# A change to a kernel

A Trainium2 kernel in raw Bass. Each change is traced through the code before it is run; then its result is given, and at the end why.

## The inputs

From the reference program:

~~~python
D_MODEL = 1024
BATCH = 1
SEQ = 512
DEPTH = 1
DEC_BATCH = 8
DEC_SEQ = 4
PAST_LEN = 2048
PAGE_SIZE = 128
HEAD_DIM = 64
RWKV_HEADS = D_MODEL // (2 * HEAD_DIM)
C_A = RWKV_HEADS * HEAD_DIM
R_DECAY = 32
R_ICLR = 32
R_GATE = 96
RW_IN = 3 * C_A + R_DECAY + R_ICLR + R_GATE
NSA_HEADS = D_MODEL // (2 * HEAD_DIM)
NSA_KV_HEADS = 2
NSA_GROUP = NSA_HEADS // NSA_KV_HEADS
C_B = NSA_HEADS * HEAD_DIM
KV_W = 2 * NSA_KV_HEADS * HEAD_DIM
CMP_LEN = 32
CMP_STRIDE = 16
CMP_RATIO = CMP_LEN // CMP_STRIDE
CMP_HIDDEN = HEAD_DIM
SEL_BLOCK = 64
N_SEL = 16
WINDOW = 512
Q_BLOCK = 64
OFF_Q = RW_IN
OFF_KVC = OFF_Q + C_B
OFF_KVS = OFF_KVC + KV_W
OFF_KVW = OFF_KVS + KV_W
OFF_NG = OFF_KVW + KV_W
OFF_MG = OFF_NG + 3 * NSA_HEADS
N_IN = OFF_MG + 2 * D_MODEL
N_GROUPS = 4
EXPERTS_PER_GROUP = 8
N_EXPERTS = N_GROUPS * EXPERTS_PER_GROUP
TOP_K = 2
D_EXPERT = D_MODEL // 2
MOE_BLOCK = 128
RMS_EPS = 1e-6
GN_EPS = 64e-5
NEG_INF = -1e30
FORCE_SCORE = 1e6
F32 = jnp.float32
~~~

The reference program's inputs, by name, type and shape:

~~~text
x_prompt: float32 [1, 512, 1024]
x_sample: float32 [8, 4, 1024]
cache_cmp_kv: float32 [1, 160, 128, 2, 2, 64]
cache_slc_kv: float32 [1, 160, 128, 2, 2, 64]
cache_win_kv: float32 [1, 8, 512, 2, 2, 64]
state_wkv: float32 [1, 8, 8, 64, 64]
state_shift: float32 [1, 8, 1696]
page_table: int32 [8, 16]
norm1: float32 [1, 1024]
w_in: float32 [1, 1024, 5048]
mu_shift: float32 [1, 1696]
w0: float32 [1, 512]
w_decay_up: float32 [1, 32, 512]
a0: float32 [1, 512]
w_iclr_up: float32 [1, 32, 512]
w_gate_up: float32 [1, 96, 512]
k_k: float32 [1, 512]
k_a: float32 [1, 512]
r_k: float32 [1, 8, 64]
ln_x_w: float32 [1, 512]
ln_x_b: float32 [1, 512]
q_norm: float32 [1, 64]
kc_norm: float32 [1, 64]
ks_norm: float32 [1, 64]
kw_norm: float32 [1, 64]
cmp_pe_k: float32 [1, 32, 64]
cmp_w1_k: float32 [1, 32, 64, 64]
cmp_b1_k: float32 [1, 64]
cmp_w2_k: float32 [1, 64, 64]
cmp_pe_v: float32 [1, 32, 64]
cmp_w1_v: float32 [1, 32, 64, 64]
cmp_b1_v: float32 [1, 64]
cmp_w2_v: float32 [1, 64, 64]
w_branch_a: float32 [1, 512, 1024]
w_branch_b: float32 [1, 512, 1024]
w_out: float32 [1, 1024, 1024]
norm2: float32 [1, 1024]
w_route_group: float32 [1, 1024, 4]
b_route_group: float32 [1, 4]
w_route_expert: float32 [1, 1024, 32]
b_route_expert: float32 [1, 32]
w_exp_gate: float32 [1, 32, 1024, 512]
w_exp_up: float32 [1, 32, 1024, 512]
w_exp_down: float32 [1, 32, 512, 1024]
~~~

## The kernel

This version passes the check below. Parts that the changes do not touch are left out, as marked.

~~~python
from contextlib import ExitStack
import concourse.bass as bass
from concourse import mybir
import numpy as np
F32 = mybir.dt.float32
F32R = mybir.dt.float32r
I32 = mybir.dt.int32
U32 = mybir.dt.uint32
ALU = mybir.AluOpType
ACT = mybir.ActivationFunctionType
AX_X = mybir.AxisListType.X
P = 128
D = 1024
KC = D // P
TPR, NB, TS = 512, 8, 4
TSM = NB * TS
T = TPR + TSM
# ... lines 18 to 29 left out
NE, CAP = 32, 64
NOV = (2 * T - 1) // CAP
NBLK = NE + NOV
HW = D * (D // 2) // P // 2
NEG = -1e30
RMS_EPS, GN_EPS = 1e-6, 64e-5
DECAY = -float(np.exp(-0.5))
JG = 6
NGATE = 2 * JG
LATE_CONSTS = ("ident", "ones", "before", "egroup", "slotval", "outside", "iota_c")
def shape_constants():
    c = {}
    p = np.arange(P)
    c["ident"] = np.eye(P)
# ... lines 44 to 48 left out
    for name, same in (("p", np.ones((P, CH), bool)), ("s", s // TS == t // TS)):
# ... lines 50 to 60 left out
    c["seq"] = ((p % TSM)[:, None] // TS == np.arange(NB)[None, :])
# ... lines 62 to 65 left out
    nb = np.arange(TSM)
# ... lines 67 to 74 left out
    c["rowtok"] = np.concatenate([(p[:, None] < TSM) & (p[:, None] // TS == 4 * h + b4[None, :]) & (p[:, None] % TS == st[None, :]) for h in range(2)], 1)
# ... lines 76 to 81 left out
    c["iota_c"] = np.repeat(np.concatenate([np.arange(CAP), np.arange(CAP)[::-1]])[None, :], P, 0)
    c["headrow"] = np.concatenate([p[:, None] == 2 * i + p[None, :] // HD for i in range(4)], 1)
    out, at, cols = {}, 0, []
# ... lines 85 to 116 left out
def project_inputs(nc, io, PS, sem, cst, z, scr, ahead):
    with ExitStack() as ctx:
        def t(name, shape, dt=F32):
            return ctx.enter_context(nc.sbuf_tensor(name, shape, dt))
# ... lines 121 to 125 left out
        wgate = scr[:, KC * T:KC * T + 2 * D].rearrange("p (b c n) -> p b c n", b=2, c=KC)
        NW = 3
        w = t("p1_w", [P, NW, KC, 512])
        NEV = 3
# ... lines 130 to 158 left out
        normed, stored = sem("p1_normed"), [sem(f"p1_stored{i}") for i in range(NEV)]
# ... lines 160 to 178 left out
        with nc.Block() as block:
# ... lines 180 to 202 left out
            def _(pool):
                nc.gpsimd.memset(z[:, 12:14, :], 0.0).then_inc(zeroed, 1)
                n_st = [0] * NEV
                for k, (s, kind, i, rows, width) in enumerate(tok_units):
                    e = k % NEV
                    pool.wait_ge(normed, k + 1)
                    r = slice(i * P, i * P + rows)
                    if i == 4:
                        for j, (at, wd) in enumerate(quarters[kind]):
                            q = slice(TSM * j, TSM * j + TSM)
# ... lines 213 to 242 left out
            def _(pe):
                for i, (s, kind, a, m, b) in enumerate(units):
# ... lines 245 to 263 left out
                    else:
                        for c in range(KC):
                            if k == 0:
                                pe.wait_ge(h_ready, c + 1)
                            if a == 4:
                                for j, (at, wd) in enumerate(quarters[kind]):
                                    last = nc.tensor.matmul(quarter_psum(i)[TSM * j:TSM * j + TSM, 0:wd], hT[:, c, TPR:T],
# ... lines 271 to 275 left out
                    if i == 0:
# ... lines 277 to 279 left out
                        nc.tensor.matmul(PS[:, 3584:3584 + TSM], cst["ones"], sq[:, 0, 512:T],
# ... lines 281 to 327 left out
            def _(dve):
# ... lines 329 to 332 left out
                    nc.vector.tensor_scalar(xg[:, c, :], xT[:, c, :], io["P"]("norm1", c), None, ALU.mult).then_inc(xg_ready, 1)
# ... lines 334 to 338 left out
                link(nc.vector.tensor_scalar(rstd[:], PS[:, 3072:3072 + T], 1.0 / D, RMS_EPS, ALU.mult, ALU.add))
# ... lines 340 to 354 left out
                for i, (s, kind, a, m, b) in enumerate(units):
# ... lines 356 to 375 left out
                    link(nc.vector.tensor_tensor(v, v, ms.unsqueeze(2).to_broadcast([n, nh, HD]), ALU.mult))
                    nc.vector.tensor_tensor(v, v, gains[rows, g, :].unsqueeze(1).to_broadcast([n, nh, HD]),
                                            ALU.mult).then_inc(normed, 1)
# ... lines 379 to 385 left out
def rwkv(nc, io, PS, sem, cst, z, hold, table, scr, ahead, low):
    Pm = io["P"]
    with ExitStack() as ctx:
        def t(name, shape, dt=F32):
            return ctx.enter_context(nc.sbuf_tensor(name, shape, dt))
# ... lines 391 to 414 left out
        wgate = scr[:, KC * T:KC * T + 2 * D].rearrange("p (b c n) -> p b c n", b=2, c=KC)
        gate = scr[:, KC * T + 2 * D:KC * T + 2 * D + 2 * T].rearrange("p (b t) -> p b t", b=2)
# ... lines 417 to 434 left out
        S = t("r_S", [P, 4, HD])
# ... lines 436 to 449 left out
        x_mm, x_out = (sem("r_xa_mm"), sem("r_xb_mm")), (sem("r_xa_out"), sem("r_xb_out"))
# ... lines 451 to 482 left out
        psX = [PS[:, o:o + 128].rearrange("p (a s) -> p a s", a=4) for o in (1280, 1792)]
# ... lines 484 to 524 left out
        with nc.Block() as block:
# ... lines 526 to 581 left out
            def _(pool):
# ... lines 583 to 591 left out
                link(G_.tensor_copy(SAT[:, :, 0, TSM:CH], v_[:, :, TPR:T]))
# ... lines 593 to 597 left out
                for at, end, n in ((0, TPR, CH), (TPR, T, TS)):
                    for c in range(4):
                        l3 = L[:, c, at:end].rearrange("p (c s) -> p c s", s=n)
                        link(G_.tensor_tensor(lw[:, c, at:end].rearrange("p (c s) -> p c s", s=n),
                                              l3[:, :, n - 1:n].to_broadcast([P, (end - at) // n, n]), l3, ALU.subtract))
# ... lines 603 to 611 left out
                for c in range(LAST - 1):
                    if c == LAST - 2:
                        pool.wait_ge(sat_mm, 1)
                        pool.wait_ge(exps, 5)
                        link(G_.tensor_tensor(S0, S0, wc[:, :, 8:16].unsqueeze(3).to_broadcast([P, 4, NB, HD]), ALU.mult))
                        pool.sem_inc(s0_decayed, 1)
                    pool.wait_ge(rs_ready, c + 1)
                    G_.tensor_tensor(Yt[:, c], Yt[:, c], st2[:, 4 * c:4 * c + 4].unsqueeze(2).to_broadcast([P, 4, HD]),
                                     ALU.mult).then_inc(gn_pool, 1)
            @block.vector
            def _(dve):
                link = Chain(dve, dchain)
                V = nc.vector
                def bc(ap, shape):
                    return ap.to_broadcast(shape)
# ... lines 627 to 786 left out
                for pr in range(4):
                    dve.wait_ge(sf_mm, pr + 1)
                    V.tensor_tensor(S0[:, pr], S0[:, pr], psF[pr].rearrange("p (b i) -> p b i", b=NB), ALU.add).then_inc(sf_out, 1)
                    if pr == 2:
                        dve.wait_ge(back_mm, 9)
                        finish(slice(TPR, T), psBackS[:, :, 0:TSM])
            @block.scalar
            def _(act):
# ... lines 795 to 831 left out
                def level(c, l):
                    k = late(l)
                    act.wait_ge(x_mm[k], steps(c, l))
                    A(parity(X[:, :, xl(l)], l, 0), packed(psX[k], l), ACT.Copy).then_inc(x_out[k], 1)
# ... lines 836 to 839 left out
                for c in range(-2, NCH):
# ... lines 841 to 851 left out
                    if early == 0:
                        act.wait_ge(s_init, 1)
                        act.wait_ge(sat_mm, 1)
                        A(SAT[:, :, :, 0:TSM], psSAT[:, :, :, 0:TSM], ACT.Copy).then_inc(sat_out, 1)
# ... lines 856 to 875 left out
            def _(pe):
# ... lines 877 to 950 left out
                def token_major(c, k3):
# ... lines 952 to 955 left out
                    for pr in range(4):
                        for h in halves:
                            if c == LAST and k3 == 1:
                                for at, src in ((h.start, BD), (h.start + TSM, KD)):
                                    last = M(psTok[at:at + TSM, 1, pr], src[h, pr, TPR:T], cst["eye2"][h, :], start=True, stop=True)
# ... lines 961 to 964 left out
                def level_x(c, l):
# ... lines 966 to 972 left out
                    for pr in range(4):
                        for h in halves:
                            last = M(packed(psX[late(l)][h, pr], l), NT[c % 2][h, pr, l], parity(TB[c % 3][h, pr, 0], l, 0),
                                     start=True, stop=True)
                    last.then_inc(x_mm[late(l)], 1)
# ... lines 978 to 1130 left out
    rows = raw[NRAW - 1].rearrange("p a k t -> p (a k t)")
    return (rows[:, 0:2048].rearrange("p (i m g d) -> p i m g d", i=4, m=4, g=2),
            rows[:, 2048:3072].rearrange("p (b i n) -> p b i n", b=2, i=4), rows[:, 3072:4096].rearrange("p (b i n) -> p b i n", b=2, i=4))
def compress(nc, io, PS, sem, cst, hold, table, kcT_p, vc_p, kcT_s, vc_s, raw, gate_p, ahead, qk, sorted_rows, Ec, pcT):
    with ExitStack() as ctx:
        def t(name, shape, dt=F32):
            return ctx.enter_context(nc.sbuf_tensor(name, shape, dt))
# ... lines 1138 to 1155 left out
        normed, kT_mm, kT_out, dchain = sem("c_normed"), sem("c_kT_mm"), sem("c_kT_out"), sem("c_dchain")
# ... lines 1157 to 1188 left out
        with nc.Block() as block:
            @block.sync
            def _(sp):
# ... lines 1192 to 1199 left out
                for br, src in enumerate((io["kvs"], io["kvw"])):
                    rr = src[0:TPR, :].rearrange("(i p) n -> p i n", p=P)
                    sp.dma_start(krow[:, br], rr[:, :, 0:P]).then_inc(ahead_in, 16)
                    sp.dma_start(vrow[:, br], rr[:, :, P:256]).then_inc(ahead_in, 16)
# ... lines 1204 to 1211 left out
            def _(pe):
                M = nc.tensor.matmul
                for kv in range(2):
                    for i in range(4):
                        last = nc.tensor.transpose(PS[:, kv * 512 + i * P:kv * 512 + i * P + P],
                                                   rows_of(ahead[i // 2])[:, i % 2, kv * P:kv * P + P], cst["ident"])
# ... lines 1218 to 1220 left out
                def turn_queries():
                    pe.wait_ge(q_in, 16 * 8)
                    for m in (2, 3, 0, 1):
# ... lines 1224 to 1227 left out
                        for i in range(4):
                            last = nc.tensor.transpose(rows_ps(m)[:, i * P:i * P + P], qrow[:, i, m].rearrange("p g d -> p (g d)"),
                                                       cst["ident"])
# ... lines 1231 to 1240 left out
                def turn_keys(br):
                    pe.wait_ge(ahead_in, 16 * 5)
                    pe.wait_ge(rows_out, 4 + br)
                    for i in range(4):
                        last = nc.tensor.transpose(rows_ps(4 + br)[:, i * P:i * P + P], krow[:, br, i], cst["ident"])
                    last.then_inc(k_mm, 1)
                def turn_compressed(i):
# ... lines 1248 to 1252 left out
                    for g in range(2):
                        for m in range(4):
                            o = 512 * g + m * P
                            last = nc.tensor.transpose(psCT(i)[:, o:o + P], Ec[:, g, 4 * i + m, :], cst["ident"])
# ... lines 1257 to 1286 left out
                def turn(r):
                    nk = length(r)
                    pe.wait_ge(normed, r + 1)
                    if r == 0:
                        for g in range(2):
                            last = nc.tensor.transpose(PS[:, 1536 + g * 32:1536 + g * 32 + nk],
                                                       kdup[0:nk, g].rearrange("p a d -> p (a d)"), cst["ident"][0:nk, 0:nk])
                    else:
                        pe.wait_ge(kT_out, r)
                        for b in range(2):
                            last = nc.tensor.transpose(PS[:, 1536 + b * P:1536 + b * P + nk], kraw[0:nk, b, 0, :],
                                                       cst["ident"][0:nk, 0:nk])
# ... lines 1299 to 1372 left out
            def _(dve):
# ... lines 1374 to 1386 left out
                def normalise(r):
# ... lines 1388 to 1404 left out
                    link(V.tensor_tensor(k, k, s3.unsqueeze(3).to_broadcast([nk, nb, 2, HD]), ALU.mult))
                    gb = gain[0:nk].unsqueeze(1).unsqueeze(1).to_broadcast([nk, nb, 2, HD])
# ... lines 1407 to 1413 left out
                    dve.sem_inc(normed, 1)
# ... lines 1415 to 1425 left out
                def compressed_weights():
                    neg = cst["cmpneg_p"].rearrange("p (i n) -> p i n", i=4).unsqueeze(2).to_broadcast([P, 4, 4, NKC_P])
# ... lines 1428 to 1432 left out
                    V.tensor_tensor(Ec[:], Ec[:], cm[:].unsqueeze(3).to_broadcast([P, 2, 16, NKC_P]), ALU.subtract
# ... lines 1434 to 1442 left out
                    V.tensor_tensor(Ec[:], Ec[:], cs[:].unsqueeze(3).to_broadcast([P, 2, 16, NKC_P]), ALU.mult
# ... lines 1444 to 1448 left out
                    link(V.tensor_tensor(bias[half[kv], 0:1], hidden_ps(0, 0)[half[kv], NKC_P:NKC_P + 1], io["P"](name)[half[kv]],
                                         ALU.add))
# ... lines 1451 to 1465 left out
def prompt_attention(nc, io, PS, sem, cst, vc_p, table, kv, wkv, raw, gate, qk, pT, pcT, E3):
    with ExitStack() as ctx:
        def t(name, shape, dt=F32):
            return ctx.enter_context(nc.sbuf_tensor(name, shape, dt))
# ... lines 1470 to 1491 left out
        with nc.Block() as block:
# ... lines 1493 to 1509 left out
            def _(pe):
# ... lines 1511 to 1520 left out
                def turn(k):
                    i, br, m = units[k]
                    pe.wait_ge(scaled, k + 1)
                    for g in range(2):
                        if k:
                            pe.wait_ge(turn_out[g], k)
                        for j in range(i + 1):
                            last = X(psP(g)[:, j * P:j * P + P], E[k % NBUF][:, g, j * P:j * P + P], cst["ident"])
# ... lines 1529 to 1560 left out
            def _(dve):
                link = Chain(dve, dchain)
                V = nc.vector
                def mask(k):
# ... lines 1565 to 1568 left out
                    link(V.tensor_tensor(last, last, cst["tri"].unsqueeze(1).to_broadcast([P, 2, P]), ALU.add))
# ... lines 1570 to 1593 left out
            def _(pool):
                for k in range(N):
# ... lines 1596 to 1598 left out
                    nc.gpsimd.tensor_tensor(e, e, co[:, k % NBUF, :].unsqueeze(2).to_broadcast([P, 2, n]), ALU.mult
# ... lines 1600 to 1632 left out
def sample_tiles(nc, ctx, raw):
    def t(name, shape, dt=F32):
        return ctx.enter_context(nc.sbuf_tensor(name, shape, dt))
    late = t("s_kv", [P, 3, NPAGES, 2, PAGE])
    return dict(kv=[raw[NRAW - 1]] + [late[:, b] for b in range(3)], qrow=t("s_qrow", [TSM, 512]), nrow=t("s_nrow", [TSM, 2, 256]),
                gate=t("s_gate", [TSM, 24]), Q=t("s_Q", [P, NB, 32]), nT=t("s_nT", [P, 2, TSM]), gr=t("s_gr", [P, 24]),
                g3=t("s_g3", [P, 3]), Es=t("s_Es", [P, PAST + TSM]), Ew=t("s_Ew", [P, 512 + TSM]), Ec=t("s_Ec", [P, 128]),
                mx=t("s_mx", [P, 3]), sm=t("s_sm", [P, 3]), pT=t("s_pT", [P, 20, P]), nTp=t("s_nTp", [TSM, 2, P]),
                pcT=t("s_pcT", [P, P]), imp0=t("s_imp0", [P, NSB]), imp=t("s_imp", [P, NSB]), top=t("s_top", [P, 8]),
                ot=t("s_ot", [P, P]), o64=t("s_o64", [P, HD]), obT=t("s_obT", [P, 4, TSM]))
def attend_and_merge(nc, block, io, PS, sem, cst, kcT_s, vc_s, table, kv_first, wkv, sa, wk, x1, first, big, second, xe,
                     slots, toks, late, w_in, routed):
    with ExitStack() as ctx:
        def t(name, shape, dt=F32, c=ctx):
            return c.enter_context(nc.sbuf_tensor(name, shape, dt))
# ... lines 1648 to 1656 left out
        wb = xe[:, 0:8 * NWB * P].rearrange("p (j k c n) -> p j k c n", j=NWB, k=2, c=4)
# ... lines 1658 to 1660 left out
        n2 = t("m_n2", [P, D])
# ... lines 1662 to 1665 left out
        xT = cst[:][:, NLATE:NLATE + 2 * D].rearrange("p (b c t) -> p b c t", b=2, c=KC)
# ... lines 1667 to 1671 left out
        t2, is_row, hot = t("m_t2", [P, 2, NE]), t("m_is_row", [P, 2, 2 * CAP]), t("m_hot", [P, 2, NE])
        empty = t("m_empty", [CAP, NE])
        hot0, slot0 = t("m_hot0", [P, 5, CAP]), t("m_slot0", [P, 2])
        pair0 = t("m_pair0", [P, 2, CAP])
        hot0_ready = sem("m_hot0_ready")
        h2_samples = xe[0:TSM, 0:D]
        def normed(p):
            return h2_samples if p == 0 else h2[:, p % 4]
        rr, ef, tot, ge, dd = late_parts(late)
# ... lines 1681 to 1687 left out
        h2_ready, h2_stored, first_stored = sem("m_h2_ready"), routed["h2_stored"], routed["first_stored"]
        lg_mm, lg_out = sem("m_lg_mm"), sem("m_lg_out")
        oh_ready, rank_mm, hot_ready, table_mm = sem("m_oh_ready"), sem("m_rank_mm"), sem("m_hot_ready"), sem("m_table_mm")
        xe_zeroed = sem("m_xe_zeroed")
        toks_ready = routed["toks_ready"]
        dchain = sem("m_dchain")
        rows = [min(P, T - i * P) for i in range(5)]
        order = (4, 0, 1, 2, 3)
# ... lines 1696 to 1739 left out
        def logits_ps(p):
            return PS[0:rows[order[p]], 3072 + 512 * (p % 2):3072 + 512 * (p % 2) + 36]
        osm, osm_out = sg[0:TSM].rearrange("p a b n -> p (a b n)")[:, 0:D], sem("m_osm_out")
        @block.sync
        def _(sp):
# ... lines 1745 to 1776 left out
            for p in range(4):
                i = order[p]
                sp.wait_ge(h2_ready, p + 1)
                sp.dma_start(io["h2_dram"][i * P:i * P + rows[i], :], normed(p)[0:rows[i]]
# ... lines 1781 to 1784 left out
        def _(pool):
# ... lines 1786 to 1794 left out
            nc.gpsimd.memset(xe[0:CAP, :], 0.0).then_inc(xe_zeroed, 1)
            pool.wait_ge(xe_zeroed, 1)
        @block.tensor
        def _(pe):
# ... lines 1799 to 1823 left out
            def small(hf):
                M(PS[:, GATEC[hf]:GATEC[hf] + 24], cst["rowtok"][0:TSM, hf * P:hf * P + P], gate[:], start=True, stop=True)
# ... lines 1826 to 1836 left out
            def turn_cmp(hf):
                pe.wait_ge(pc_ready, hf + 1)
                X(PS[0:NKC_S, PCC[hf]:PCC[hf] + P], Ec[:, 0:NKC_S], cst["ident"]).then_inc(pc_mm, 1)
# ... lines 1840 to 1845 left out
            def turn_rows(hf):
                pe.wait_ge(e_out, hf + 1)
                k = 0
                for rnd, n in enumerate(turns[hf]):
# ... lines 1850 to 1853 left out
                    for j in range(n):
                        if rnd == len(turns[hf]) - 1:
                            src, w = ((Es, PAST), (Ew, 512))[j]
                            last = X(PS[0:TSM, o + j * P:o + j * P + P], src[:, w:w + TSM], cst["ident"])
                        else:
                            src = Es[:, k * P:k * P + P] if k < 16 else Ew[:, (k - 16) * P:(k - 15) * P]
                            last = X(PS[:, o + j * P:o + j * P + P], src, cst["ident"])
# ... lines 1861 to 1879 left out
            def turn_back(hf):
                pe.wait_ge(o_out, hf + 1)
                X(PS[0:HD, BACK[hf]:BACK[hf] + P], o64[:], cst["ident"]).then_inc(back_mm, 1)
            id32 = cst["ident"][0:TSM, 0:TSM]
# ... lines 1884 to 1902 left out
            pe.wait_ge(back_out, 1)
            small(1)
            pe.wait_ge(pages, 16 * 24)
            pe.wait_ge(pages_pool, 16 * 24)
            pe.wait_ge(pages_act, 16 * NPAGES)
            for c in range(4):
                if c >= 2:
                    pe.wait_ge(score_out, c - 1)
                at = 2560 - 512 * (c % 2)
                for b, r, q in tiles(1):
                    last = M(PS[r, at:at + 512], q, kvs[1][b][:, 4 * c:4 * c + 4, 0, :], start=True, stop=True)
                last.then_inc(score_mm, 1)
                if c == 1:
                    turn_cmp(1)
                if c == 2:
                    importance(1)
            unit(0)
            unit(1)
            pe.wait_ge(win_in, 64)
            pe.wait_ge(score_out, 4)
            window_scores(1)
            unit(2)
            unit(3)
            unit(4)
            turn_rows(1)
            values(1)
            unit(5)
            turn_back(1)
            for u in range(JG, 2 * KC):
                unit(u)
            pe.wait_ge(merged, 2 * KC)
            pe.wait_ge(wo_in, 32)
            pe.wait_ge(wr_ready, 1)
            def project_samples():
                for c in range(KC):
                    for j in range(4):
                        last = M(PS[TSM * j:TSM * j + TSM, 3584:3840], mT[:, c, TPR:T],
                                 wo[j // 2][:, c, 256 * (j % 2):256 * (j % 2) + 256], start=(c == 0), stop=(c == KC - 1))
                last.then_inc(out_mm, 1)
            def project(i, hf, cs):
                n = 2 * i + hf
                if n >= 2 and cs[0] == 0:
                    pe.wait_ge(x1_ready, n)
                for c in cs:
                    last = M(PS[0:rows[i], 512 * (n % 2):512 * (n % 2) + 512], mT[:, c, i * P:i * P + rows[i]],
                             wo[hf][:, c, :], start=(c == 0), stop=(c == KC - 1))
                if cs[-1] == KC - 1:
                    last.then_inc(out_mm, 1)
            def turn(p, h):
                i = order[p]
                pe.wait_ge(x1_ready, 2 * p + h if p else 1)
                if p:
                    pe.wait_ge(turn_out, 2 * (p - 1) + h + 1)
                for c in range(4 * h, 4 * h + 4):
                    last = nc.tensor.transpose(PS[:, 2048 + c * P:2048 + c * P + rows[i]],
                                               x1[0:rows[i], i, c * P:c * P + P], cst["ident"][0:rows[i], 0:rows[i]])
                last.then_inc(turn_mm, 1)
            def logits(p):
                i = order[p]
                if p == 1:
                    pe.wait_ge(osm_out, 4)
                if p >= 2:
                    pe.wait_ge(lg_out, p - 1)
                for c in range(KC):
                    if c % 4 == 0:
                        pe.wait_ge(turn_out, 2 * p + c // 4 + 1)
                    last = M(logits_ps(p), xT[:, p % 2, c, 0:rows[i]], wr[:, c, :], start=(c == 0), stop=(c == KC - 1))
                last.then_inc(lg_mm, 1)
            def rank(p):
                pe.wait_ge(oh_ready, p + 1)
                last = M(PS[:, 1024:1024 + NE], cst["before"], ohs[:], start=True, stop=(p == 0))
                if p:
                    last = M(PS[:, 1024:1024 + NE], cst["ones"], cum[:, p - 1], start=False, stop=True)
                last.then_inc(rank_mm, 1)
            def table(p):
                pe.wait_ge(hot_ready, p + 1)
                if p == 0:
                    M(PS[0:CAP, 1536:1536 + NE], cst["ident"][:, 0:CAP], cst["ident"][:, CAP:CAP + NE], start=True, stop=False)
                for k in range(2):
                    for odd in range(2):
# ... lines 1983 to 1988 stand in the diff
            turn(0, 1)
            project(0, 0, range(4, 8))
            logits(0)
            project(0, 1, range(0, 4))
            turn(1, 0)
            project(0, 1, range(4, 8))
            rank(0)
            for q in (2, 3, 4):
                i = order[q]
                project(i, 0, range(0, 2))
                turn(q - 1, 1)
                project(i, 0, range(2, 4))
                logits(q - 1)
                if q == 2:
                    table(0)
                project(i, 0, range(4, 8))
                project(i, 1, range(0, 4))
                rank(q - 1)
                project(i, 1, range(4, 6))
                turn(q, 0)
                project(i, 1, range(6, 8))
# ... lines 2010 to 2025 stand in the diff
            def cmp_exp(hf):
                act.wait_ge(cexp_in, hf + 1)
                A(Ec[:, 0:NKC_S], Ec[:, 0:NKC_S], ACT.Exp, bias=mx[:, 0:1], scale=0.125,
                  accum_out=sm[:, 0:1]).then_inc(cexp_out, 1)
            def row_exp(hf):
                act.wait_ge(e_in, hf + 1)
                A(Es[:], Es[:], ACT.Exp, bias=mx[:, 1:2], scale=0.125, accum_out=sm[:, 1:2])
                A(Ew[:], Ew[:], ACT.Exp, bias=mx[:, 2:3], scale=0.125, accum_out=sm[:, 2:3]).then_inc(e_out, 1)
            load_pages(act, table, page_at, io["slc_pool"], 1, pages_act, (1,), (0, 1))
            cmp_exp(0)
            load_pages(act, table, page_at, io["slc_pool"], 1, pages_act, (1,), (1, 2))
            row_exp(0)
            load_pages(act, table, page_at, io["slc_pool"], 1, pages_act, (1,), (2, 4))
            act.wait_ge(o_mm, 1)
            act.dma_start(oT[:, 0, :, 0:TH], io["oa_dram"][:, :, 0:TH]).then_inc(o_in[0], 16)
            act.dma_start(oT[:, 1, :, 0:TH], io["ob_dram"][:, :, 0:TH]).then_inc(o_in[1], 16)
            load_branch(act, 0)
            cmp_exp(1)
            for c in range(4):
                act.wait_ge(score_mm, c + 1)
                at = 2560 - 512 * (c % 2)
                A(Es[:, 512 * c:512 * c + 512], PS[:, at:at + 512], ACT.Copy).then_inc(score_out, 1)
            row_exp(1)
            for u in range(NEARLY, 2 * KC):
                n = u % 2
                act.wait_ge(gates_mm, u + 1)
                if u >= NEARLY + 2:
                    act.wait_ge(merged, u - 1)
                A(sg[:, n], gate_ps(u), ACT.Sigmoid).then_inc(sig_out, 1)
            act.wait_ge(out_mm, 1)
            for j in range(4):
                A(osm[:, 256 * j:256 * j + 256], PS[TSM * j:TSM * j + TSM, 3584:3840], ACT.Copy).then_inc(osm_out, 1)
            def turned(p, h):
                r = rows[order[p]]
                act.wait_ge(turn_mm, 2 * p + h + 1)
                if p >= 2:
                    act.wait_ge(lg_mm, p - 1)
                A(xT[:, p % 2, 4 * h:4 * h + 4, 0:r],
                  PS[:, 2048 + 512 * h:2560 + 512 * h].rearrange("p (c t) -> p c t", c=4)[:, :, 0:r], ACT.Copy).then_inc(turn_out, 1)
            def square(p, h):
                i = order[p]
                r = rows[i]
                act.wait_ge(x1_ready, 2 * p + h if p else 1)
                if p:
                    act.wait_ge(sq_out, 2 * p + h - 1)
                A(trash[0:r, 512 * h:512 * h + 512], x1[0:r, i, 512 * h:512 * h + 512], ACT.Square, accum_out=sq[0:r, p, h:h + 1]).then_inc(sq_out, 1)
            def root(p):
                act.wait_ge(root_in, p + 1)
                A(ss[:, p:p + 1], ss[:, p:p + 1], ACT.Sqrt).then_inc(root_out, 1)
            def scale(p):
                r = rows[order[p]]
                act.wait_ge(rstd_ready, p + 1)
                act.wait_ge(xn_ready, 2 * p + 2)
                A(normed(p)[0:r], normed(p)[0:r], ACT.Copy, scale=ss[0:r, p:p + 1]).then_inc(h2_ready, 1)
            square(0, 0)
            square(0, 1)
            root(0)
            turned(0, 0)
            turned(0, 1)
            scale(0)
            turned(1, 0)
            square(1, 0)
            for q in (2, 3, 4, 5):
                turned(q - 1, 1)
                square(q - 1, 1)
                root(q - 1)
                scale(q - 1)
                if q < 5:
                    turned(q, 0)
                    square(q, 0)
            act.wait_ge(h2_ready, 5)
            act.dma_start(io["h2_dram"][3 * P:4 * P, :], h2[:, 0]).then_inc(h2_stored, 16)
        @block.vector
        def _(dve):
            link = Chain(dve, dchain)
            V = nc.vector
            def merge_unit(u):
                n, j = units[u]
                if u < NEARLY:
# ... lines 2105 to 2120 left out
            def window_rows(hf):
                new = cst["new_s"][:, hf * TSM:hf * TSM + TSM]
# ... lines 2123 to 2125 left out
                link(V.tensor_tensor(Ew[:, 512:512 + TSM], PS[:, WNEWC[hf]:WNEWC[hf] + TSM], new, ALU.add))
# ... lines 2127 to 2148 left out
            def score_rows(hf):
                new = cst["new_s"][:, hf * TSM:hf * TSM + TSM]
# ... lines 2151 to 2154 left out
                link(V.tensor_tensor(Es[:, 0:PAST].rearrange("p (j t) -> p j t", t=HD),
                                     (Es if hf else PS)[:, 0:PAST].rearrange("p (j t) -> p j t", t=HD),
                                     imp[:, 0:NSB - 1].unsqueeze(2).to_broadcast([P, NSB - 1, HD]), ALU.add))
                link(V.tensor_tensor(Es[:, PAST:PAST + TSM], PS[:, NEWC[hf]:NEWC[hf] + TSM], new, ALU.add))
# ... lines 2159 to 2162 left out
            def rows_turned(hf):
                k = 0
                for rnd, n in enumerate(turns[hf]):
                    dve.wait_ge(turn1_mm, rounds_before[hf] + rnd + 1)
                    o = turn_at(hf, rnd)
                    if rnd == len(turns[hf]) - 1:
                        link(V.tensor_copy(nTp[:], PS[0:TSM, o:o + 2 * P].rearrange("p (k r) -> p k r", k=2)))
# ... lines 2170 to 2208 left out
            gated_rows(0)
            rows_back(0)
            cmp_rows(1)
            cmp_weights(1)
            blocks_chosen(1)
            merge_unit(0)
            merge_unit(1)
            window_rows(1)
            score_rows(1)
            merge_unit(2)
            merge_unit(3)
            merge_unit(4)
            rows_turned(1)
            gated_rows(1)
            rows_back(1)
            link(V.tensor_copy(oT[:, 1, :, TPR:T], obT[:]))
            dve.sem_inc(samples_in, 1)
            merge_unit(5)
            for u in range(JG, 2 * KC):
                merge_unit(u)
                if u == NEARLY + 2:
                    dve.wait_ge(small_in, 16 * 8)
                    link(V.memset(ss[:], 1.0))
                    link(V.memset(sq[:], 1.0))
                    link(V.memset(gl[:], NEG))
                    link(V.memset(lg[:], 0.0))
                    link(V.memset(cum[:, 0], 0.0))
                    V.tensor_tensor(wr[:], wr[:], io["P"]("norm2", 0, KC).unsqueeze(2).to_broadcast([P, KC, 36]),
                                    ALU.mult).then_inc(wr_ready, 1)
            def samples():
                dve.wait_ge(osm_out, 4)
                V.tensor_tensor(x1[0:TSM, 4, :], x1[0:TSM, 4, :], osm[:], ALU.add).then_inc(x1_ready, 1)
                dve.wait_ge(x1_ready, 1)
                dve.wait_ge(xe_zeroed, 1)
                V.tensor_tensor(h2_samples, x1[0:TSM, 4, :], n2[0:TSM, :], ALU.mult).then_inc(xn_ready, 2)
            def half(p, hf):
                i = order[p]
                n = 2 * i + hf
                dve.wait_ge(out_mm, n + 2)
                cols = slice(512 * hf, 512 * hf + 512)
                xs = x1[:, i, cols]
                V.tensor_tensor(xs, xs, PS[:, 512 * (n % 2):512 * (n % 2) + 512], ALU.add).then_inc(x1_ready, 1)
                dve.wait_ge(x1_ready, 2 * p + hf)
                V.tensor_tensor(h2[:, p % 4, cols], xs, n2[:, cols], ALU.mult).then_inc(xn_ready, 1)
            def stats(p):
                dve.wait_ge(sq_out, 2 * p + 2)
                link(V.tensor_tensor(ss[:, p:p + 1], sq[:, p, 0:1], sq[:, p, 1:2], ALU.add))
                link(V.tensor_scalar(ss[:, p:p + 1], ss[:, p:p + 1], 1.0 / D, RMS_EPS, ALU.mult, ALU.add))
                dve.sem_inc(root_in, 1)
                dve.wait_ge(root_out, p + 1)
                link(V.reciprocal(ss[:, p:p + 1], ss[:, p:p + 1]))
                dve.sem_inc(rstd_ready, 1)
            def choose(p):
                i = order[p]
                r = rows[i]
                dve.wait_ge(lg_mm, p + 1)
                link(V.scalar_tensor_tensor(out=lg[0:r, i, :], in0=logits_ps(p), scalar=ss[0:r, p:p + 1], in1=br[0:r, :],
                                            op0=ALU.mult, op1=ALU.add))
                dve.sem_inc(lg_out, 1)
                link(V.tensor_copy(gl[:, 0:4], lg[:, i, 0:4]))
                link(V.max(g8[:], gl[:]))
                link(V.max_index(gi[:], g8[:], gl[:]))
                link(V.tensor_copy(gf[:], gi[:, 0:1]))
                link(V.tensor_scalar(em[:], cst["egroup"], gf[:, 0:1], NEG, ALU.not_equal, ALU.mult))
                link(V.tensor_tensor(em[:], em[:], lg[:, i, 4:36], ALU.add))
                link(V.max(e8[:], em[:]))
                link(V.max_index(ei[:], e8[:], em[:]))
                link(V.tensor_copy(ef[:, i], ei[:, 0:2]))
                if i == 4:
                    link(V.tensor_scalar(ef[:, 4], ef[:, 4], cst["outside"], None, ALU.add))
                if p:
                    dve.wait_ge(rank_mm, p)
                    dve.wait_ge(table_mm, p)
                link(V.tensor_tensor(oh[:], cst["iota_c"][:, 0:NE].unsqueeze(1).to_broadcast([P, 2, NE]),
                                     ef[:, i].unsqueeze(2).to_broadcast([P, 2, NE]), ALU.is_equal))
                link(V.tensor_tensor(ohs[:], oh[:, 0], oh[:, 1], ALU.add))
                dve.sem_inc(oh_ready, 1)
                link(V.tensor_tensor(cum[:, p], cum[:, p - 1], ohs[:], ALU.add) if p else V.tensor_copy(cum[:, 0], ohs[:]))
                sv = cst["slotval"].rearrange("p (k i) -> p k i", k=2)[:, :, i:i + 1]
# ... lines 2288 to 2306 stand in the diff
            choose(0)
            half(1, 1)
            place(0)
            for q in (2, 3, 4):
                stats(q - 1)
                choose(q - 1)
                half(q, 0)
                place(q - 1)
                half(q, 1)
            stats(4)
            choose(4)
            place(4)
            link(V.tensor_copy(tot[:], cum[:, 4]))
            dve.wait_ge(table_mm, 5)
            link(V.tensor_scalar(empty[:], PS[0:CAP, 1536:1536 + NE], 0.5, float(1 << 20), ALU.is_lt, ALU.mult))
            link(V.scalar_tensor_tensor(out=slots[:, 0:NE], in0=PS[0:CAP, 1536:1536 + NE], scalar=-1.0, in1=empty[:],
                                        op0=ALU.add, op1=ALU.add))
            link(V.tensor_scalar(toks[:, 0:NE], slots[:, 0:NE], 1, None, ALU.arith_shift_right))
            dve.sem_inc(toks_ready, 1)
def expert_set(big):
    return [big[:, 2 * HW * m:2 * HW * (m + 1)] for m in range(3)]
def late_parts(late):
    return (late[:, 0:10].rearrange("p (i k) -> p i k", k=2), late[:, 10:20].rearrange("p (i k) -> p i k", k=2),
            late[:, 20:52], late[:, 52:72].rearrange("p (i g) -> p i g", g=4), late[:, 72:77].unsqueeze(2))
def expert_matrix(io, m, e):
    src = io[("w_exp_gate", "w_exp_up", "w_exp_down")[m]]
    return src[bass.ds(e, 1)].rearrange("a (p c) n -> p (a c n)", p=P)
def experts(nc, block, io, PS, sem, cst, wk, x1, first, big, second, xe_all, slots, toks, ids, late, w_in, routed):
    with ExitStack() as ctx:
        def t(name, shape, dt=F32):
            return ctx.enter_context(nc.sbuf_tensor(name, shape, dt))
        DE = D // 2
        FC = DE // P
        NS = 3
        w = [[m[:] for m in first], expert_set(big), [m[:] for m in second]]
        NX = 3
        xe = xe_all[0:CAP].rearrange("p (b n) -> p b n", b=NX)
        xs = t("e_xs", [P, 2, KC, CAP])
        hs = big[:, 6 * HW:6 * HW + FC * CAP].rearrange("p (c t) -> p c t", c=FC)
        g = t("e_g", [CAP, 2, DE])
        ye_all = t("e_ye", [P, 2, D])
        ye = ye_all[0:CAP]
        gi, si = (big[0:CAP, 6 * HW + FC * CAP + i:6 * HW + FC * CAP + i + 1].bitcast(I32) for i in range(2))
        x_in, y_stored = [sem(f"e_x_in{i}") for i in range(NX)], [sem("e_y_st0"), sem("e_y_st1")]
        x_mm, x_out, gu_mm, silu_out = routed["x_mm"], sem("e_x_out"), sem("e_gu_mm"), sem("e_silu_out")
        h_out, h_mm, hs_out, y_mm = sem("e_h_out"), sem("e_h_mm"), sem("e_hs_out"), sem("e_y_mm")
        y_out, idx_ready, paced, pe_paced = sem("e_y_out"), sem("e_idx_ready"), sem("e_paced"), sem("e_pe_paced")
        exp_out, oh_ready, sum_mm, hot_ready, table_mm, tables = (sem("e_exp_out"), sem("e_oh_ready"), sem("e_sum_mm"),
                                                                  sem("e_hot_ready"), sem("e_table_mm"), sem("e_tables"))
        dchain = sem("e_dchain")
        rr, ef, tot, ge, dd = late_parts(late)
        taken = [0]
        scratch = cst[:][:, NLATE:NCST - NLATE_HELD]
        def part(*shape, dt=F32):
            n = int(np.prod(shape))
            taken[0] += n
            ap = scratch[:, taken[0] - n:taken[0]]
            names = " ".join("abc"[:len(shape)])
            ap = ap if dt == F32 else ap.bitcast(dt)
            return ap.rearrange(f"p ({names}) -> p {names}", **dict(zip("abc", shape)))
        kki, kkf, row, blk, gs = part(10, dt=I32), part(10), part(10), part(10), part(5)
        cnti, nov, inc, exc = part(NE, dt=I32), part(NE), part(NE), part(NE)
        oh, t2 = part(10, NE), part(10, NE)
        is_row, is_blk = part(10, CAP), part(10, NOV)
        ov = scratch[:, taken[0] - 10 * (2 * NE + CAP + NOV):][:, 0:NOV * NE].rearrange("p (a b) -> p a b", b=NE)
        ovs, empty = part(NOV), part(NOV)[0:CAP]
        psTot, psTab = PS[:, 3072:3072 + NE], PS[0:CAP, 3584:3584 + NOV]
        y2 = [w[2][i // 2][:, 2 * D * (i % 2):2 * D * (i % 2) + 2 * D].rearrange("p (k n) -> p k n", k=2) for i in range(5)]
        row_in, added, out_st = [sem(f"e_row_in{i}") for i in range(5)], sem("e_added"), sem("e_out_st")
        rows_done = sem("e_rows_done")
        tiles = (4, 0, 1, 2, 3)
        LAST = NE - 6
        rows = [min(P, T - i * P) for i in range(5)]
        top, low = slice(0, CAP), slice(CAP, 2 * CAP)
        psX = PS[:, 0:512].rearrange("p (c t) -> p c t", c=KC)
        psG, psU = PS[top, 512:1024], PS[low, 1024:1536]
        psH = PS[:, 1536:1536 + FC * CAP].rearrange("p (c t) -> p c t", c=FC)
        psY = (PS[top, 2048:2560], PS[low, 2560:3072])
        def loads_of(n, s):
            return 16 * (n // NS + 1)
# ... lines 2387 to 2397 left out
        def _(sp):
            sp.wait_ge(routed["h2_stored"], 16 * 4)
            sp.dma_start(w[2][1], expert_matrix(io, 1, 2)).then_inc(w_in[2][1], 16)
            sp.wait_ge(x_mm, 1)
# ... lines 2402 to 2422 left out
        def _(pool):
            def gather(b, rows):
                pool.indirect_dma_start(xe[:, b, :], None, io["h2_dram"], bass.IndirectOffsetOnAxis(ap=rows, axis=0),
# ... lines 2426 to 2429 left out
            pool.wait_ge(routed["first_stored"], 16)
            pool.wait_ge(routed["h2_stored"], 16 * 4)
            pool.wait_ge(routed["toks_ready"], 1)
            for n in range(1, NX):
                gather(n, toks[:, n:n + 1])
            for n in range(2):
                pool.wait_ge(x_mm, n + 1)
                gather(n, toks[:, n + NX:n + NX + 1])
            for n in range(NE):
                ahead = n + 2 + NX
                if ahead < NE:
                    pool.wait_ge(x_mm, n + 3)
# ... lines 2442 to 2460 left out
        def _(pe):
            M, X = nc.tensor.matmul, nc.tensor.transpose
            def rows_in(n, i, arrivals):
# ... lines 2464 to 2466 left out
                for c in range(KC):
                    last = X(psX[:, c, :], xe[:, i, c:D:KC], cst["ident"][0:CAP, 0:CAP])
                last.then_inc(x_mm, 1)
# ... lines 2470 to 2479 left out
            def hidden(n, b):
# ... lines 2481 to 2483 left out
                for c in range(FC):
                    last = X(psH[:, c, :], g[:, b, c:DE:FC], cst["ident"][0:CAP, 0:CAP])
                last.then_inc(h_mm, 1)
            def down(n, s, arrivals):
# ... lines 2488 to 2490 left out
                for c in range(FC):
                    for hf, ps in enumerate(psY):
                        last = M(ps, hs[:, c, :], w[s][2][:, c * D + hf * DE:c * D + hf * DE + DE],
# ... lines 2494 to 2525 left out
        def _(act):
            A = nc.scalar.activation
            def rows_out(n, b):
                act.wait_ge(x_mm, n + 1)
                A(xs[:, b], psX, ACT.Copy).then_inc(x_out, 1)
# ... lines 2531 to 2533 left out
            def y_high(n, b):
                act.wait_ge(y_mm, 2 * n + 2)
                A(ye[:, b, DE:D], psY[1], ACT.Copy).then_inc(y_out, 1)
            act.wait_ge(routed["toks_ready"], 1)
# ... lines 2538 to 2560 left out
        def _(dve):
# ... lines 2562 to 2572 left out
            ie = cst["iota_c"][:, 0:NE].unsqueeze(1).to_broadcast([P, 10, NE])
            flat = rr.rearrange("p i k -> p (i k)")
            def counts():
                link(V.tensor_copy(kki, flat))
                link(V.tensor_scalar(kki, kki, CAP.bit_length() - 1, None, ALU.arith_shift_right))
                link(V.tensor_copy(kkf, kki))
                link(V.scalar_tensor_tensor(out=row, in0=kkf, scalar=-float(CAP), in1=flat, op0=ALU.mult, op1=ALU.add))
                link(V.tensor_tensor(oh, ie, ef.rearrange("p i k -> p (i k)").unsqueeze(2).to_broadcast([P, 10, NE]), ALU.is_equal))
                dve.wait_ge(sum_mm, 1)
                link(V.tensor_scalar(cnti, psTot, float(CAP - 1), None, ALU.add))
                link(V.tensor_scalar(cnti, cnti, CAP.bit_length() - 1, None, ALU.arith_shift_right))
# ... lines 2584 to 2587 left out
                link(V.tensor_tensor(t2, oh, exc.unsqueeze(1).to_broadcast([P, 10, NE]), ALU.mult))
# ... lines 2589 to 2592 left out
            def one_hots():
                link(V.tensor_tensor(is_row, cst["iota_c"][:, 0:CAP].unsqueeze(1).to_broadcast([P, 10, CAP]),
                                     row.unsqueeze(2).to_broadcast([P, 10, CAP]), ALU.is_equal))
                link(V.tensor_tensor(is_blk, cst["iota_c"][:, 0:NOV].unsqueeze(1).to_broadcast([P, 10, NOV]),
                                     blk.unsqueeze(2).to_broadcast([P, 10, NOV]), ALU.is_equal))
                blk4 = is_blk.rearrange("p (i k) o -> p i k o", k=2)
                for k in range(2):
                    link(V.tensor_tensor(blk4[:, :, k], blk4[:, :, k],
                                         cst["slotval"][:, 5 * k:5 * k + 5].unsqueeze(2).to_broadcast([P, 5, NOV]), ALU.mult))
                dve.sem_inc(hot_ready, 1)
            def overflow_tables():
                dve.wait_ge(table_mm, 1)
                link(V.tensor_scalar(empty, psTab, 0.5, float(1 << 20), ALU.is_lt, ALU.mult))
                link(V.scalar_tensor_tensor(out=slots[:, NE:NBLK], in0=psTab, scalar=-1.0, in1=empty, op0=ALU.add, op1=ALU.add))
                link(V.tensor_scalar(toks[:, NE:NBLK], slots[:, NE:NBLK], 1, None, ALU.arith_shift_right))
                link(V.tensor_tensor(ov, inc.unsqueeze(1).to_broadcast([P, NOV, NE]),
                                     cst["iota_c"][:, 0:NOV].unsqueeze(2).to_broadcast([P, NOV, NE]), ALU.is_le))
                link(V.reduce_sum(ovs, ov, AX_X))
                link(V.tensor_scalar(ovs, ovs, float(NE - 1), None, ALU.min))
# ... lines 2612 to 2654 left out
def tail(nc, io, PS, sem, cst, kcT_s, vc_s, table, kv, wkv, sa, wk, x1, first, big, second, xe, slots, toks, ids, late):
    w_in = [[sem(f"w_in{s}_{m}") for m in range(3)] for s in range(3)]
    routed = {k: sem("t_" + k) for k in ("toks_ready", "h2_stored", "first_stored", "x_mm")}
    with nc.Block() as block:
        attend_and_merge(nc, block, io, PS, sem, cst, kcT_s, vc_s, table, kv, wkv, sa, wk, x1, first, big, second, xe,
                         slots, toks, late, w_in, routed)
        experts(nc, block, io, PS, sem, cst, wk, x1, first, big, second, xe, slots, toks, ids, late, w_in, routed)
def build(nc, io):
    with ExitStack() as ctx:
# ... lines 2664 to 2671 left out
        PS = ctx.enter_context(nc.psum_tensor("PS", [P, 4096], F32))
        cst_t = ctx.enter_context(nc.sbuf_tensor("cst", [P, NCST], F32))
# ... lines 2674 to 2680 left out
        cst = Consts()
        io["par_sb"] = par
        io["P"] = lambda name, c=0, n=1: par[:, PAR_AT[name][0] + c:PAR_AT[name][0] + c + n]
        with ExitStack() as c2:
# ... lines 2685 to 2693 left out
            with nc.sbuf_tensor("scr", [P, 7680], F32) as scr, nc.sbuf_tensor("z", [P, 14, TP], F32) as z:
# ... lines 2695 to 2701 left out
            with nc.sbuf_tensor("qk", [P, 6, TPR], F32) as qk, nc.sbuf_tensor("sorted", [P, 4 * NPAGES * 2 * PAGE], F32) as rows:
# ... lines 2703 to 2710 left out
        xe = ctx.enter_context(nc.sbuf_tensor("xe", [P, 3 * D], F32))
# ... lines 2712 to 2714 left out
        x1 = ctx.enter_context(nc.sbuf_tensor("x1", [P, 5, D], F32))
        slots, toks = (ctx.enter_context(nc.sbuf_tensor(n, [CAP, NBLK], I32)) for n in ("slots", "toks"))
        ids = ctx.enter_context(nc.sbuf_tensor("ids", [P, NBLK + 1], I32))
        late = cst[:][:, NCST - NLATE_HELD:NCST]
        stage(tail, cst, kcT_s, vc_s, table, kv, wkv, sa, wk, x1, first, big, second, xe, slots, toks, ids, late)
# ... lines 2720 to 2735 left out
def kernel(**inputs):
# ... lines 2737 to 2750 left out
    tokens = np.concatenate([w["x_prompt"].reshape(TPR, D), w["x_sample"].reshape(TSM, D)], 0)
# ... lines 2752 to 2773 left out
    take("y", (T, D))
# ... lines 2775 to 2781 left out
    scratch("h2_dram", (T, D))
    scratch("y2_dram", (2 * T, D))
    scratch("slots_dram", (CAP * NBLK, 1), I32)
    scratch("ids_dram", (1, NBLK + 1), I32)
    scratch("x1_dram", (P, 5, D))
# ... lines 2787 to 2799 left out
    give("w_out", w["w_out"].reshape(KC, P, 2, D // 2).transpose(2, 1, 0, 3))
    give("norm2_rows", np.broadcast_to(w["norm2"][None], (P, D)))
# ... lines 2802 to 2815 left out
    return (o["y"][0:TPR].reshape(1, TPR, D), o["y"][TPR:].reshape(NB, TS, D), cp, sp, wp, wkv_p, sh[None, 0:1],
            cs, ss, o["win_s"].reshape(1, NB, 512, 2, 2, HD), wkv_s, sh[None, 1:])
~~~

## The check

Each version is built for the chip and then run in the instruction-level simulator with its race detector on. The run must end, and the outputs must be finite and agree with the reference within bounds. A version can fail by a data race, a semaphore race, a deadlock, NaN or inf, wrong values, a read of memory that it has not written, or a refusal by the build. The simulator fills memory that was never written with NaN and refuses most reads of bytes that still belong to an earlier tile. The race detector takes semaphore waits and drains, with what follows from them, as order. Queue order serves between TensorE's matmuls and transposes, except in the row-tile case below; on another engine it does not order a compute instruction's write after an earlier compute instruction's read, whatever the distance. It also counts as data races, when nothing orders them, two engines on one PSUM bank and 32-partition quadrant, reads included; two matmuls from different row tiles of one tiling mode into one bank and quadrant; and two Pool instructions in which different Q7 cores both read or both write the same 16 partitions, the cores being counted from each operand's start partition. A wait on an engine's compute instruction covers its earlier compute instructions. Most reads of SBUF or PSUM bytes last written under another tensor's name are refused, padding included.

## Change 1, to the kernel above

~~~diff
--- before.py
+++ after.py
@@ -1983,6 +1983,18 @@
                         last = M(PS[0:CAP, 1536 + odd:1536 + NE:2], is_row[:, k, odd * CAP:odd * CAP + CAP], hot[:, k, odd:NE:2],
                                  start=False, stop=(p == 4 and k == 1 and odd == 1))
                 last.then_inc(table_mm, 1)
+            def first_rows(p):
+                i = order[p]
+                pe.wait_ge(h2_ready, p + 1)
+                pe.wait_ge(hot0_ready, p + 1)
+                if p == 0:
+                    pe.wait_ge(xe_zeroed, 1)
+                    M(PS[:, 0:KC * CAP], cst["ident"][TSM:CAP, :], xe[TSM:CAP, 0:KC * CAP], start=True, stop=False)
+                for c in range(KC):
+                    last = M(PS[:, c * CAP:c * CAP + CAP], normed(p)[0:rows[i], c:D:KC], hot0[0:rows[i], i, :],
+                             start=False, stop=(p == 4 and c == KC - 1))
+                if p == 4:
+                    last.then_inc(routed["x_mm"], 1)
             project_samples()
             project(0, 0, range(0, 4))
             turn(0, 0)
@@ -2010,16 +2022,13 @@
                 table(q - 1)
             turn(4, 1)
             logits(4)
+            first_rows(0)
+            first_rows(1)
             rank(4)
+            first_rows(2)
             table(4)
-            pe.wait_ge(h2_ready, 5)
-            pe.wait_ge(hot0_ready, 5)
-            psX = PS[:, 0:512].rearrange("p (c t) -> p c t", c=KC)
-            for c in range(KC):
-                for p in range(5):
-                    i = order[p]
-                    last = M(psX[:, c, :], normed(p)[0:rows[i], c:D:KC], hot0[0:rows[i], i, :], start=(p == 0), stop=(p == 4))
-            last.then_inc(routed["x_mm"], 1)
+            first_rows(3)
+            first_rows(4)
         @block.scalar
         def _(act):
             A = nc.scalar.activation
@@ -2288,19 +2297,25 @@
                 link(V.tensor_tensor(hot[:], oh[:], sv.to_broadcast([P, 2, NE]), ALU.mult))
                 link(V.tensor_tensor(ge[:, i], gl[:, 0:4], g8[:, 0:1].to_broadcast([P, 4]), ALU.subtract))
                 link(V.tensor_tensor(dd[:, i], e8[:, 1:2], e8[:, 0:1], ALU.subtract))
+            def first_rows(p):
+                i = order[p]
+                link(V.scalar_tensor_tensor(out=slot0[:], in0=ef[:, i], scalar=float(4 * T), in1=rr[:, i], op0=ALU.mult, op1=ALU.add))
+                link(V.tensor_tensor(pair0[:], cst["iota_c"][:, 0:CAP].unsqueeze(1).to_broadcast([P, 2, CAP]),
+                                     slot0[:].unsqueeze(2).to_broadcast([P, 2, CAP]), ALU.is_equal))
+                link(V.tensor_tensor(hot0[:, i], pair0[:, 0], pair0[:, 1], ALU.add))
+                dve.sem_inc(hot0_ready, 1)
             def place(p):
                 i = order[p]
                 dve.wait_ge(rank_mm, p + 1)
                 link(V.tensor_tensor(t2[:], oh[:], PS[:, 1024:1024 + NE].unsqueeze(1).to_broadcast([P, 2, NE]), ALU.mult))
                 link(V.reduce_sum(rr[:, i], t2[:], AX_X))
+                if p == 4:
+                    first_rows(p)
                 link(V.tensor_tensor(is_row[:], cst["iota_c"].unsqueeze(1).to_broadcast([P, 2, 2 * CAP]),
                                      rr[:, i].unsqueeze(2).to_broadcast([P, 2, 2 * CAP]), ALU.is_equal))
                 dve.sem_inc(hot_ready, 1)
-                link(V.scalar_tensor_tensor(out=slot0[:], in0=ef[:, i], scalar=float(4 * T), in1=rr[:, i], op0=ALU.mult, op1=ALU.add))
-                link(V.tensor_tensor(pair0[:], cst["iota_c"][:, 0:CAP].unsqueeze(1).to_broadcast([P, 2, CAP]),
-                                     slot0[:].unsqueeze(2).to_broadcast([P, 2, CAP]), ALU.is_equal))
-                link(V.tensor_tensor(hot0[:, i], pair0[:, 0], pair0[:, 1], ALU.add))
-                dve.sem_inc(hot0_ready, 1)
+                if p < 4:
+                    first_rows(p)
             samples()
             stats(0)
             half(1, 0)
~~~

### Trace

1. The hunks in order.
 - PE, new `first_rows(p)`: waits on `h2_ready`, `hot0_ready` and `xe_zeroed`. At p=0 it runs one matmul over PS columns 0:512 (bank 0) with `start=True`. Every p then gets KC=8 matmuls into 64-column pieces of bank 0 with `start=False`, and p=4 increments `x_mm`.
 - PE tail: the c-outer, p-inner loop and its two waits for 5 go. The five calls stand around `rank(4)` and `table(4)`.
 - DVE: the `slot0`/`pair0`/`hot0` lines become `first_rows(p)`. It is called before `is_row` at p=4 and after `hot_ready` for p<4.

2. Can the PE waits be met? After `logits(4)`, `first_rows(0)` needs `h2_ready` 1 and `hot0_ready` 1, which come from ACT `scale(0)` and DVE `place(0)`. `first_rows(1)` needs 2 and 2, from `scale(1)` and `place(1)`. `rank(4)` needs `oh_ready` 5 from `choose(4)`, which itself waits `rank_mm` 4, `table_mm` 4 and `lg_mm` 5, all issued earlier on PE. `first_rows(2)` needs 3 and 3. `table(4)` needs `hot_ready` 5, which `place(4)` gives after `rank_mm` 5. `first_rows(3)` needs 4 and 4, and `first_rows(4)` needs 5 and 5. `scale(4)` depends on `root(4)` and `xn_ready` 10, neither of which hangs on the moved matmuls. No cycle forms.

3. Is `hot0_ready` still counted in tile order? For p=0..3 it is raised at the end of `place(p)`, and for p=4 before `hot_ready`. One DVE queue gives 1..5 in p order, and each write goes through `link`. `slot0[:]` reads `rr[:, i]`, written by the linked `reduce_sum` just above in `place(4)`. `is_row` reads `rr` only. The order closes.

4. Is bank 0 free of the projection when the zero matmul comes? `project(i, 0, ...)` uses n=2i, so bank 0; the last is i=3, n=6. DVE `half(4, 0)` reads it and raises `x1_ready` to 8, and `half(4, 1)` raises it to 9. PE `turn(4, 1)` waits `x1_ready` for 2·4+1=9, ahead of `first_rows(0)`. That wait replaces the cover the removed `h2_ready` 5 gave. `rank` writes column 1024 (bank 2), `table` column 1536 (bank 3), and the turns use banks 4 and 5, so none touches bank 0.

5. What are the operands of the zero matmul? `M(PS[:, 0:KC * CAP], cst["ident"][TSM:CAP, :], xe[TSM:CAP, 0:KC * CAP], start=True, stop=False)`: TSM=32, CAP=64, so the stationary operand is partitions 32–63 × 128 columns and the moving one is partitions 32–63 × 512. The output is 128 partitions × 512 fp32, exactly one bank. The bytes come from `memset(xe[0:CAP, :], 0.0).then_inc(xe_zeroed, 1)`, and PE waits `xe_zeroed` 1. DVE's `h2_samples` writes `xe[0:TSM, 0:D]`, partitions 0–31 only, so rows 32–63 stay zero. The product is finite zero.

6. Do gathers overwrite `xe` columns 0:512 too early? `gather(n, ...)` for n=1,2 goes to buffers at columns 1024 and up. The gather into buffer 0 waits `x_mm` 1, raised by the last matmul. That ordering holds.

7. Are the accumulate bits right? The Trainium skill's PSUM page says a first matmul clears the bits over its bank and quadrants and sets those it writes. The zero matmul covers all 512 columns and all four quadrants, so the eight interleaved column groups add onto zero. In value terms, with the writes landing in issue order, the sums equal the old ones. `normed(4)` is `h2[:, 0]` and `normed(0)` lies in `xe`, so no tile is overwritten between its use and another's.

8. Which row tiles do the first writes come from? The zero matmul has K=32 starting at partition 32, so a 32-row tile at row 32. The next instruction is `first_rows(0)`, c=0: i=order[0]=4, `rows[4]` = min(128, 544−512) = 32. Its operands are `normed(0)[0:32, 0:1024:8]`, that is `xe` partitions 0–31 × 128 columns, and `hot0[0:32, 4, :]`, partitions 0–31. So K=32 starting at partition 0: the 32-row tile at row 0. M is 128 in both, so both use the same mode, 32 rows by 128 columns, in different row tiles.

9. Do they meet in PSUM? The zero matmul writes bank 0, all quadrants, columns 0:512. c=0 writes `PS[:, 0:64]`, the same bank, quadrants and bytes; c=1..7 write the rest, to column 511. Is there an order between them? The three waits all stand before the zero matmul. After it the `for c in range(KC)` loop issues at once; `M(...)` there carries no increment and PE waits on nothing. Queue order is the only order. The TensorE page describes tiles in distinct row groups running concurrently, a few ns apart, and the PSUM page says two TensorE writes from different row tiles of one mode into one bank and quadrant collide. The check names exactly that pair as a data race, and says queue order does not serve across row tiles.

10. Did the old loop have such a pair? It ran p=0 with K=32 at partition 0 and then K=128 at partition 0, never a 32-row tile at row 32. The later new pairs, K=32 at row 0 then K=128, are also of different modes. Only the zero matmul, placed at rows 32–63 to avoid the sample rows, makes the clash.

11. Could something else separate them? `first_rows(0)` is the first call, and `M` gets no semaphore argument at the zero matmul. The definition of `M` in this block is left out; its other uses show a plain matmul that returns an instruction, with waits written outside it.

12. Weighing: semaphores, `xe` lifetime, bank reuse against DVE and the arithmetic all hold. The one fault is the unordered pair zero matmul (row tile 32) and c=0 matmul (row tile 0) in bank 0, met on every schedule since they are adjacent in the queue. The forecast is a data race reported on PSUM bank 0.

Verdict before the run: it fails with a data race (chance of passing: 8 in 100).

### Result

The version failed with a data race.

~~~text
PsumBankConflict: PSUM bank conflict (core 0): PE WRITE(PS) and the earlier PE WRITE(PS) both use PSUM bank 0, partitions 0-31, and nothing orders them: the earlier instruction is PE instruction #4443 and engine PE is only synchronized with PE instructions through #4434. PSUM collision: two Tensor Engine matmuls from different row tiles (stationary operands at SBUF partitions 32 and 0, tiling mode 32x128) write the same PSUM bank quadrant (partitions 0-127 and 0-127) without ordering. The PE array runs different row tiles of one tiling mode concurrently; on trn2 this is NRT error 1004 (PSUM_COLLISION) at 4 or more fp32 columns per matmul and silently wrong sums at 1-2 columns.
Prior Instruction I-10895 :  PE Matmult wait:S[m_xe_zeroed]>=1 out=[dt.float32@PS_set:[[4096, 128], [1, 512]]] in=[dt.float32@xe_set+98304:[[3072, 32], [1, 512]], dt.float32@cst_set+97600:[[3050, 32], [1, 128]]] start_tensor_calc=True stop_tensor_calc=False tile_size=(32, 128) tile_position=(32, 0) 
Current Instruction I-10896 :  PE Matmult out=[dt.float32@PS_set:[[4096, 128], [1, 64]]] in=[dt.float32@m_hot0_set+256:[[320, 32], [1, 64]], dt.float32@xe_set:[[3072, 32], [8, 128]]] start_tensor_calc=False stop_tensor_calc=False tile_size=(32, 128) tile_position=(0, 0) 
~~~

## Trying a fix

Steps 8 and 9 found this. I-10895 is the zero matmul, `tile_position=(32, 0)`; I-10896 is `first_rows(0)` at c=0, position (0, 0), without a wait. The repair must put a completion wait between them; `xe_zeroed`, already awaited here at 1, can carry it.

~~~diff
--- before.py
+++ after.py
@@ -1990,5 +1990,6 @@
                 if p == 0:
                     pe.wait_ge(xe_zeroed, 1)
-                    M(PS[:, 0:KC * CAP], cst["ident"][TSM:CAP, :], xe[TSM:CAP, 0:KC * CAP], start=True, stop=False)
+                    M(PS[:, 0:KC * CAP], cst["ident"][TSM:CAP, :], xe[TSM:CAP, 0:KC * CAP], start=True, stop=False).then_inc(xe_zeroed, 1)
+                    pe.wait_ge(xe_zeroed, 2)
                 for c in range(KC):
                     last = M(PS[:, c * CAP:c * CAP + CAP], normed(p)[0:rows[i], c:D:KC], hot0[0:rows[i], i, :],
~~~

The wait for 2 needs the Pool memset and the completed zero matmul, so every piece of bank 0 follows it. The second increment comes after PE has waited for 1, hence after the only increment that the Pool and DVE waits for 1 count, and it cannot race them. Later matmuls in bank 0 start at row 0. The remaining risk is a left-out use of `xe_zeroed` or a fault the first one hid. Chance of passing: 90 in 100.

The patched version passed the check.

The run confirms that the completion wait closes the conflict and that the second increment of `xe_zeroed` races no wait; the patched version was not run on a chip. This is a cure: it orders the zeroing matmul before the pieces that write the same bank. The pieces c=1 to c=7 of `first_rows(0)` need that order too, and the same wait gives it; the pieces of `first_rows` all start at row 0, so they need no further wait among themselves. A completion wait was not the only possible repair, as the try's "must" says: a zeroing matmul from the row tile at row 0 would leave no such pair either.

## Why change 1 failed

The deciding rule is in the Trainium skill's PSUM page and in the check's text: different row tiles of one tiling mode may not write one bank and quadrant unordered, and TensorE queue order does not serve there. Before the change no zeroing matmul at row 32 stood before the group.

A run on a chip would be harmed: the PSUM page records error 1004 from four fp32 columns per matmul, and these write 512 and 64. This kernel was not run on one.

The trace in hindsight. The forecast of the trace was right, and steps 8 and 9 decided it. Step 3 is false in "`is_row` reads `rr` only": that instruction also reads `cst["iota_c"]`; its conclusion stands. Step 12's "one fault" is too narrow: the matmuls c=1 to c=7 of `first_rows(0)` are in the row tile at row 0 too, and are as unordered after the zero matmul as c=0 is. Step 5's "rows 32–63 stay zero" rests partly on left-out lines, since `wb` also views `xe` and its loads are not printed beside the memset; the right values of the patched version, which still reads those rows, agree with a zero source. The passing run settles, for the simulator, that the waits, the accumulation onto zero and the later K=128 matmuls hold. Step 11's left-out `M` is settled: the message shows no wait on the second matmul.

To carry over. When a matmul with fewer than 128 contraction rows writes the same PSUM bank and quadrant as another matmul of the same tiling mode, before or after it, compare the start partitions of the operands: two K=32 matmuls at partitions 32 and 0 are in different row tiles, and queue order does not separate their writes.
